# A change to a kernel

A Trainium2 kernel in raw Bass. Each change is traced through the code before it is run; then its result is given, and at the end why.

## The inputs

From the reference program:

~~~python
D_MODEL = 1024
BATCH = 1
SEQ = 256
DEPTH = 2
CTX_LEN = 256
GRID_W = 64
HG_HEADS = 4
HG_DK = 128
HG_DV = 128
HG_WIDTH = HG_HEADS * HG_DK
POOL_WINDOWS = (2, 4, 8, 16)
POOL_GROUPS = len(POOL_WINDOWS)
POOL_WIDTH = 512
POOL_GD = POOL_WIDTH // POOL_GROUPS
D_FF = 2816
CHUNK = 64
N_MOD = 9
EPS = 1e-6
IN_SIZES = (HG_WIDTH, HG_WIDTH, HG_WIDTH, HG_HEADS * HG_DV, HG_HEADS * HG_DV, POOL_WIDTH, D_MODEL, D_MODEL)
IN_COLS = sum(IN_SIZES)
IN_SPLITS = tuple(int(s) for s in np.cumsum(IN_SIZES)[:-1])
kernel_name = 'hgrn2_pool_macaron_hybrid'
_drawn_inputs = setup_inputs
def setup_inputs(seed: int = 0) -> dict:
    key = jax.random.key(seed)
    ks = jax.random.split(key, 19)
    nrm = lambda k, shape, s: jax.random.normal(k, shape, jnp.float32) * s
    return {
        'x': nrm(ks[0], (BATCH, SEQ, D_MODEL), 1.0),
        'c': nrm(ks[1], (BATCH, D_MODEL), 1.0),
        'ctx': nrm(ks[2], (BATCH, CTX_LEN, D_MODEL), 1.0),
        'c_ctx': nrm(ks[3], (D_MODEL,), 1.0),
        'ada_w': nrm(ks[4], (DEPTH, D_MODEL, N_MOD * D_MODEL), D_MODEL ** -0.5),
        'ada_b': nrm(ks[5], (DEPTH, N_MOD * D_MODEL), 0.02),
        'norm_w': 1.0 + nrm(ks[6], (DEPTH, 3, D_MODEL), 0.02),
        'ffn_wg': nrm(ks[7], (DEPTH, 2, D_MODEL, D_FF), D_MODEL ** -0.5),
        'ffn_wu': nrm(ks[8], (DEPTH, 2, D_MODEL, D_FF), D_MODEL ** -0.5),
        'ffn_wd': nrm(ks[9], (DEPTH, 2, D_FF, D_MODEL), D_FF ** -0.5),
        'w_in': nrm(ks[10], (DEPTH, D_MODEL, IN_COLS), D_MODEL ** -0.5),
        'lower_bounds': nrm(ks[11], (2, DEPTH, HG_WIDTH), 0.5),
        'hg_norm_w': 1.0 + nrm(ks[12], (DEPTH, HG_HEADS * HG_DV), 0.02),
        'pool_w': nrm(ks[13], (DEPTH, POOL_GROUPS, POOL_GD, POOL_GD), POOL_GD ** -0.5),
        'pool_scale': 1.0 + nrm(ks[14], (DEPTH, POOL_WIDTH), 0.02),
        'w_branch_a': nrm(ks[15], (DEPTH, HG_HEADS * HG_DV, D_MODEL), (HG_HEADS * HG_DV) ** -0.5),
        'w_branch_b': nrm(ks[16], (DEPTH, POOL_WIDTH, D_MODEL), POOL_WIDTH ** -0.5),
        'w_out': nrm(ks[17], (DEPTH, D_MODEL, D_MODEL), D_MODEL ** -0.5),
        'final_norm_w': 1.0 + nrm(ks[18], (D_MODEL,), 0.02),
    }
def setup_inputs(seed=0):
    import zlib
    import numpy as np
    out = dict(_drawn_inputs(seed))
    spreads = {}
    factors = {'ctx': 5.795,
     'c_ctx': 4.887,
     'norm_w': 2.801,
     'lower_bounds': 8.0,
     'hg_norm_w': 8.0,
     'pool_scale': 6.244,
     'final_norm_w': 2.903}
    for name, (base, spread) in spreads.items():
        noise = np.random.default_rng([zlib.crc32(name.encode()), seed]).standard_normal(out[name].shape)
        drawn = base * np.exp(spread * noise) if base else spread * noise
        out[name] = __import__('jax').numpy.asarray(drawn.astype(out[name].dtype))
    for name, factor in factors.items():
        out[name] = (out[name] * factor).astype(out[name].dtype)
    return out
~~~

## The kernel

This version passes the check below. Parts that the changes do not touch are left out, as marked.

~~~python
from contextlib import ExitStack
import numpy as np
import concourse.bass as bass
import concourse.mybir as mybir
from concourse.alu_op_type import AluOpType as ALU
ACT = mybir.ActivationFunctionType
F32 = mybir.dt.float32
F32R = mybir.dt.float32r
BF16 = mybir.dt.bfloat16
U8 = mybir.dt.uint8
P = 128
D = 1024
ND = D // P
TOK = 256
ALL = 2 * TOK
NLAYER = 2
NMOD = 9
NF = 2816 // P
PARTS = (8, 8, 6)
NH = 4
NG = 4
WINDOWS = (2, 4, 8, 16)
GRID_W = 64
EPS = 1e-6
UNIT = 1024
RING = 4
AHEAD = 3
START = 2 * ND
NLEVEL = 7
STEP_CROSS, STEP_STATE = NLEVEL + 1, NLEVEL + 2
NSTEP = NLEVEL + 3
FFN_UNITS = 2 * NF + len(PARTS) * ND
MIX_UNITS = 4 + 4 + 3 * 6 + 6 + 2 * ND + ND
LAYER_UNITS = 2 * FFN_UNITS + MIX_UNITS
N_UNITS = START + NLAYER * LAYER_UNITS
FFN_ADA = NF + 2 * ND
N_ADA = NLAYER * NMOD * ND - START
C_NORM = 0
C_ADAB = C_NORM + NLAYER * 3 * ND
C_HGW = C_ADAB + NLAYER * NMOD * ND
C_PSC = C_HGW + NLAYER * NH
C_LB = C_PSC + NLAYER * NG
C_FIN = C_LB + 2 * NLAYER * NH
N_COLS = C_FIN + ND
def ffn_base(layer, which):
    return START + layer * LAYER_UNITS + which * (FFN_UNITS + MIX_UNITS)
def mix_base(layer):
    return START + layer * LAYER_UNITS + FFN_UNITS
def ada_plan():
    plan, at = {}, 0
    for key, n in (((0, "ffn0"), FFN_ADA), ((0, "mix"), ND + 4), ((0, "ffn1"), FFN_ADA),
                   ((1, "ffn0"), FFN_ADA), ((1, "mix"), 2)):
        plan[key] = (at, n)
        at += n
    assert at == N_ADA
    return plan
ADA = ada_plan()
def program(nc, resid_in, c_in, c_cols_in, cols_in, poolw_in, box_in, masks_in, ident_in, weights, adaw, out):
    with ExitStack() as stack:
        sem = lambda name: stack.enter_context(nc.semaphore(name))
        at = [16640]
        def sb(name, shape, dt=F32, where=None):
            size = int(np.prod(shape[1:])) * mybir.dt.size(dt)
            offset = at[0] if where is None else where
            if where is None:
                at[0] += (size + 31) // 32 * 32
            return nc.alloc_sbuf_tensor_at(name, list(shape), dt, offset=offset), offset
        raw, raw_at = sb("raw", [P, RING, UNIT])
        w_lo, _ = sb("w_lo", [P, RING, ND, P], F32R, raw_at)
        w_hi, _ = sb("w_hi", [P, RING, ND, P], F32R)
        ada_raw, _ = sb("ada_raw", [P, 2, D])
        silu_c, _ = sb("silu_c", [P, 2, D])
        junk, _ = sb("junk", [P, 2, D], BF16)
        u_hi, u_hi_at = sb("u_hi", [P, ND, ALL], F32R)
        u_lo, _ = sb("u_lo", [P, ND, ALL], F32R)
        h, _ = sb("h", [P, ND, ALL])
        hid_hi, hid_hi_at = sb("hid_hi", [P, 8, ALL], F32R)
        hid_lo, hid_lo_at = sb("hid_lo", [P, 8, ALL], F32R)
        a_hi, a_lo = hid_hi[:, 0:4, :], hid_lo[:, 0:4, :]
        p_hi, p_lo = hid_hi[:, 4:8, :], hid_lo[:, 4:8, :]
        box = [sb(f"box{s}", [P, 2, NG, TOK], F32, at_)[0]
               for s, at_ in enumerate((hid_hi_at + 8192, hid_lo_at + 8192))]
        S, T, A, AX, scan_at = [], [], [], [], []
        for par in range(2):
            t, where = sb(f"S{par}", [P, 4, ALL])
            scan_at.append(where)
            S.append(t)
            T.append(sb(f"T{par}", [P, 2, ALL])[0])
            A.append(sb(f"A{par}", [P, 2, 2 * TOK])[0])
            AX.append(sb(f"AX{par}", [P, 2, TOK])[0])
        v, v_at = sb("v", [P, 4, NH * P])
        masks_f, _ = sb("masks_f", [P, NLEVEL, P], F32, v_at)
        gs, _ = sb("gs", [P, 2, ALL])
        sig_a, sig_a_at = sb("sig_a", [P, ND, ALL])
        m_hi, _ = sb("m_hi", [P, ND, ALL], F32R, scan_at[0])
        m_lo, _ = sb("m_lo", [P, ND, ALL], F32R, sig_a_at)
        silu_t, _ = sb("silu_t", [P, 2, ALL], F32, scan_at[0])
        hid_t, _ = sb("hid_t", [P, 2, ALL], F32, scan_at[0] + 4096)
        pv, _ = sb("pv", [P, 4, NG * P], F32, scan_at[0])
        dpool, _ = sb("dpool", [P, NG, ALL], F32, scan_at[0] + 8192)
        sq, _ = sb("sq", [P, 2, ALL], F32, scan_at[1])
        sq_sum, _ = sb("sq_sum", [P, ALL], F32, scan_at[1] + 4096)
        diag, _ = sb("diag", [P, ALL // P, P], F32, scan_at[1] + 6144)
        norm_t, _ = sb("norm_t", [P, 4, ALL], F32, scan_at[1] + 8192)
        sig_b, _ = sb("sig_b", [P, 2, ALL], F32, scan_at[1])
        mix_t, _ = sb("mix_t", [P, 2, 2, ALL], F32, scan_at[1] + 4096)
        start_w = [sb(f"start_w{n}", [P, START // 2, UNIT], F32, at_)[0] for n, at_ in enumerate((u_hi_at, hid_hi_at))]
        start_rows, _ = sb("start_rows", [P, 4, 512], F32, scan_at[1] + 8192)
        head_t, _ = sb("head_t", [P, 2, ALL])
        r_cols, _ = sb("r_cols", [P, 2, ALL // P])
        c_cols, _ = sb("c_cols", [P, ND, 2])
        cols, _ = sb("cols", [P, N_COLS])
        mod, _ = sb("mod", [P, 2, NLAYER * NMOD * ND])
        scale_c, _ = sb("scale_c", [P, 2, ND])
        shift_c, _ = sb("shift_c", [P, 2, ND])
        gate_c, _ = sb("gate_c", [P, 2, ND])
        lb_e, _ = sb("lb_e", [P, 4, NLAYER * 2 * NH])
        lb, _ = sb("lb", [P, 2, NLAYER, NH])
        one_lb, _ = sb("one_lb", [P, 2, NLAYER, NH])
        masks, _ = sb("masks", [P, NLEVEL, P], U8)
        ident, _ = sb("ident", [P, P])
        ones, _ = sb("ones", [P, P])
        eps_c, _ = sb("eps_c", [P, 1])
        sqrt_junk, _ = sb("sqrt_junk", [P, 1])
        poolw, _ = sb("poolw", [P, NG, P])
        assert at[0] <= 229344, at[0]
        bank = [stack.enter_context(nc.psum_tensor(f"bank{i}", [P, 512], F32)) for i in range(8)]
# ... lines 128 to 131 left out
        s_used = sem("units_multiplied")
# ... lines 133 to 156 left out
        s_uhi = sem("u_hi_ready")
        s_ulo = sem("u_lo_ready")
        s_chain = sem("vector_chain")
        s_proj = sem("projection_out")
        s_vout = sem("v_out")
        s_sga = sem("sig_a_out")
        s_prep = sem("operands_ready")
        s_score = sem("scored")
        s_merge = sem("merged")
        s_cross = sem("cross_copied")
        s_av = sem("head_out")
        s_hsq = sem("head_squared")
        s_x1 = sem("head_weighted")
        s_hss = sem("head_total")
# ... lines 171 to 180 left out
        s_pmm = sem("pool_products")
        s_phi = sem("p_hi_ready")
        s_plo = sem("p_lo_ready")
        s_sgb = sem("sig_b_out")
        s_mt = sem("merge_a")
        s_mg = sem("branches_merged")
        s_fin = sem("out_rows")
        s_out = sem("out_stored")
        def view(t, offset, *dims):
            whole = t[:]
            return bass.AP(whole.tensor, offset, [[whole.ap[0][0], P]] + [list(x) for x in dims])
        def streams(ntok):
            return range(ntok // TOK)
        def span(s):
            return slice(s * TOK, (s + 1) * TOK)
        block = stack.enter_context(nc.Block())
        @block.sync
        def _(sp):
            sp.dma_start(c_cols[:], c_cols_in).then_inc(s_ccland, 16)
            for k in range(ND):
                sp.dma_start(start_w[k // 4][:, 2 * (k % 4):2 * (k % 4) + 2, :],
                             weights[2 * k:2 * k + 2].rearrange("a p n -> p a n")).then_inc(s_start[k], 16)
                if k == ND // 2:
                    sp.dma_start(h[:], resid_in).then_inc(s_hland, 16)
            for u in range(RING):
                sp.dma_start(raw[:, u, :], weights[START + u]).then_inc(s_raw[u], 16)
            with sp.Fori(START // RING + 1, N_UNITS // RING) as i:
                for j in range(RING):
                    sp.wait_ge(s_used, i * RING + (j - RING + 1))
                    sp.dma_start(raw[:, j, :], weights[bass.ds(i * RING + j, 1)].rearrange("a p n -> (a p) n")
                                 ).then_inc(s_raw[j], 16)
            for d in range(ND):
                sp.wait_ge(s_fin, d + 1)
                sp.dma_start(out[:, d, :], sig_a[:, d, 0:TOK]).then_inc(s_out, 16)
            sp.wait_ge(s_out, 16 * ND)
        @block.gpsimd
        def _(pool):
            pool.memset(ones[:], 1.0).then_inc(s_const, 1)
            pool.memset(eps_c[:], EPS).then_inc(s_const, 1)
            pool.wait_ge(s_diag, 1)
            pool.dma_start(silu_c[:], c_in.partition_broadcast(P)).then_inc(s_cland, 16)
            for n in range(2):
                pool.dma_start(ada_raw[:, n, :], adaw[n]).then_inc(s_aland[n], 16)
            pool.dma_start(masks_f[:], masks_in).then_inc(s_mland, 16)
            def load(first, count):
                with pool.Fori(first // 2, (first + count) // 2) as i:
                    for j in range(2):
                        pool.wait_ge(s_ada, i * 4 + 2 * j)
                        pool.dma_start(ada_raw[:, j, :], adaw[bass.ds(i * 2 + j, 1)].rearrange("a p n -> (a p) n")
                                       ).then_inc(s_aland[j], 16)
            def mixer_tables(layer):
                pool.wait_ge(s_used, mix_base(layer))
                if layer:
                    pool.wait_ge(s_pmm, NG * layer)
                for s in range(2):
                    pool.dma_start(box[s][:], box_in[s]).then_inc(s_box, 16)
                pool.dma_start(poolw[:], poolw_in[layer]).then_inc(s_box, 16)
            load(2, ADA[(0, "mix")][0] - 2)
            mixer_tables(0)
            load(ADA[(0, "mix")][0], ADA[(1, "mix")][0] - ADA[(0, "mix")][0])
            mixer_tables(1)
            load(*ADA[(1, "mix")])
        @block.tensor
        def _(pe):
            def half(ps, slot, k0, k1, hi, lo, unit_wait, chunk_wait=None, done=False, start=None, stop=None):
                if unit_wait is not None:
                    pe.wait_ge(s_lo, unit_wait - START)
                for k in range(k0, k1):
                    if chunk_wait is not None:
                        pe.wait_ge(chunk_wait[0], chunk_wait[1] + k + 1)
                    first = k == k0 if start is None else start and k == k0
                    last = k == k1 - 1 if stop is None else stop and k == k1 - 1
                    pe.matmul(ps, w_hi[:, slot, k, :], hi(k), start=first, stop=False)
                    pe.matmul(ps, w_hi[:, slot, k, :], lo(k), start=False, stop=False)
                    mm = pe.matmul(ps, w_lo[:, slot, k, :], hi(k), start=False, stop=last)
                if done:
                    mm.then_inc(s_used, 1)
            def totals(ps, squares, nt):
                for t in range(nt // P):
                    mm = pe.matmul(ps[:, t:t + 1], squares[:, t * P:(t + 1) * P], ones[:, 0:1],
                                   start=True, stop=True)
                return mm
            def start_columns():
                pe.wait_ge(s_load, 32)
                for b in range(START):
                    if b % 4 == 0:
                        pe.wait_ge(s_rows, b // 4 + 1)
                    mm = pe.matmul(bank[6][:, 2 * b:2 * b + 2], start_rows[0:2, b // 4, b % 4 * P:(b % 4 + 1) * P],
                                   ident[0:2, 0:2], start=True, stop=True)
                mm.then_inc(s_cols, 1)
            def norm_total(n):
                nt = norm_tok(n)
                pe.wait_ge(s_sqs, (ND + 1) * (n + 1))
                totals(bank[4], sq_sum, nt).then_inc(s_ssq, 1)
                if n == 0:
                    start_columns()
                pe.wait_ge(s_diag, n + 1)
                pe.matmul(bank[5][:, 0:nt], ones[:], view(diag, 0, [1, nt]), start=True, stop=True).then_inc(s_bc, 1)
# ... lines 279 to 297 left out
                def up(i, b):
                    pe.wait_ge(s_up_free, i * 2 + (hid + b + 1))
                    for j in (2 * b, 2 * b + 1):
                        half(bank[j][:, 0:ntok], j, 0, ND, hi, lo, i * 4 + (base + j + 1), done=True)
# ... lines 302 to 318 left out
                    res += ND
            def scan_step(layer, head, step):
                n = layer * NH + head
                Sh = S[head % 2]
                ps = bank[6 if step == STEP_STATE else 4 + step % 2]
                pe.wait_ge(s_prep, NSTEP * n + step + 1)
                tiles = range(2 * (ffn_tok(layer, 1) // TOK))
                if step == STEP_STATE:
                    for a in range(2):
                        k0 = TOK + a * P
                        pe.matmul(ps[:, a * TOK:(a + 1) * TOK], Sh[:, 0, k0:k0 + P], Sh[:, 2, 0:TOK],
                                  start=True, stop=False)
                        mm = pe.matmul(ps[:, a * TOK:(a + 1) * TOK], Sh[:, 3, k0:k0 + P], Sh[:, 1, 0:TOK],
# ... lines 332 to 338 left out
                else:
                    for t in tiles:
                        if step == 0:
                            mm = pe.matmul(ps[:, t * P:(t + 1) * P], Sh[:, 2, t * P:(t + 1) * P],
                                           Sh[:, 1, t * P:(t + 1) * P], start=True, stop=True)
                            continue
                        hb = 1 << (step - 1)
                        for key, query, side in ((0, 2, hb), (3, 1, 0)):
                            cut = [2 * hb, P // (2 * hb)], [1, hb]
                            mm = pe.matmul(view(ps, t * P + side, *cut), Sh[:, key, t * P:(t + 1) * P],
                                           view(Sh, query * ALL + t * P + side, *cut), start=True, stop=True)
                mm.then_inc(s_score, 1)
            def head_out(layer, head):
                n = layer * NH + head
                par = head % 2
                vh = lambda tile: v[:, tile, head * P:(head + 1) * P]
                pe.wait_ge(s_merge, (NLEVEL + 1) * (n + 1))
                pe.wait_ge(s_cross, 2 * (n + 1))
                pe.wait_ge(s_proj, 6 * (n + 1))
                o = bank[7]
                for a in range(2):
                    pe.matmul(o[:, 0:TOK], vh(a), A[par][:, 0, a * TOK:(a + 1) * TOK], start=(a == 0), stop=False)
                for a in range(2):
                    mm = pe.matmul(o[:, 0:TOK], vh(2 + a), AX[par][:, a, :], start=False, stop=(a == 1))
                if ffn_tok(layer, 1) == ALL:
                    for a in range(2):
                        mm = pe.matmul(o[:, TOK:ALL], vh(2 + a), A[par][:, 1, a * TOK:(a + 1) * TOK],
                                       start=(a == 0), stop=(a == 1))
                mm.then_inc(s_av, 1)
            def head_total(layer, head):
                n = layer * NH + head
                pe.wait_ge(s_hsq, n + 1)
                totals(bank[6], head_t[:, 0, :], ffn_tok(layer, 1)).then_inc(s_hss, 1)
            def head_spread(layer, head):
                n = layer * NH + head
                nt = ffn_tok(layer, 1)
                pe.wait_ge(s_hdg, n + 1)
                pe.matmul(bank[6][:, 0:nt], ones[:], head_t[:, 0, 0:nt], start=True, stop=True).then_inc(s_hbc, 1)
            def natural(ps0, unit, j, ntile, half_of=(0, 2), u_wait=None):
                slot = unit % RING
# ... lines 379 to 502 left out
        def _(act):
            tables = [0]
            def split_next(base, i, j):
                act.wait_ge(s_used, i * 4 + (base + j - RING + 1) if i is not None else base + j - RING + 1)
                landed = (base + j - START) // RING + 1
                act.wait_ge(s_raw[j % RING], ((i + landed) if i is not None else landed) * 16)
                act.activation(view(w_hi, (j % RING) * UNIT, [1, UNIT]), raw[:, j % RING, :], ACT.Copy
                               ).then_inc(s_hi, 1)
            def square(n, i, d, res):
                nt = norm_tok(n)
                at4 = (lambda x: i * 4 + x) if i is not None else (lambda x: x)
                act.wait_ge(s_res, at4(4 + res + d + 1))
                if n or d:
                    act.wait_ge(s_sqs, at4((ND + 1) * n + d))
                src = h[:, bass.ds(at4(d), 1), 0:nt].rearrange("p a n -> p (a n)")
                act.activation(sq[:, d % 2, 0:nt], src, ACT.Square).then_inc(s_sq, 1)
            def load_sqrt():
                tables[0] += 1
                act.activation(sqrt_junk[:], eps_c[:], ACT.Sqrt).then_inc(s_table, 1)
                act.wait_ge(s_table, tables[0])
# ... lines 523 to 538 left out
            def ffn(layer, which, n_norm):
# ... lines 540 to 548 left out
                for part, n in enumerate(PARTS):
                    with act.Fori(0, n // 2) as i:
                        for b in range(2):
# ... lines 552 to 556 left out
                            act.activation(hid_hi[:, bass.ds(i * 2 + b, 1), 0:nt].rearrange("p a n -> p (a n)"),
                                           hid_t[:, b, 0:nt], ACT.Copy).then_inc(s_hid_hi, 1)
                    base += 2 * n
                    hid += n
# ... lines 561 to 576 left out
                    base += ND
            def proj(layer, head, which, ps, nt):
                par = head % 2
                if which == 0:
                    if layer * NH + head >= 2:
                        act.wait_ge(s_x1, layer * NH + head - 1)
                    act.activation(S[par][:, 1, 0:nt], ps[:, 0:nt], ACT.Silu).then_inc(s_proj, 1)
                elif which == 3:
                    act.activation(gs[:, par, 0:nt], ps[:, 0:nt], ACT.Silu).then_inc(s_proj, 1)
                else:
                    act.activation(T[par][:, which - 1, :], ps[:], ACT.Sigmoid).then_inc(s_proj, 1)
                    act.activation(S[par][:, 0 if which == 1 else 3, :], ps[:], ACT.Sigmoid, scale=-1.0
                                   ).then_inc(s_proj, 1)
            def head_std(n, nt):
                act.wait_ge(s_hss, n + 1)
                act.activation(r_cols[:, 1, 0:nt // P], bank[6][:, 0:nt // P], ACT.Sqrt, bias=eps_c[:],
                               scale=1.0 / P).then_inc(s_hstd, 1)
            def head_hi(layer, head, nt):
                act.wait_ge(s_at, layer * NH + head + 1)
                act.activation(a_hi[:, head, 0:nt], head_t[:, 1, 0:nt], ACT.Copy).then_inc(s_ahi, 1)
            def mixer(layer, n_norm):
                nt = ffn_tok(layer, 1)
                base = mix_base(layer)
                norm(n_norm)
                for j in range(4):
                    if j == 3:
                        split_next(base, None, j + AHEAD)
                        act.wait_ge(s_used, base + 4)
                        for t in range(4):
                            ins = act.activation(v[:, t, :], bank[t][:], ACT.Copy)
                        ins.then_inc(s_vout, 1)
                    else:
                        split_next(base, None, j + AHEAD)
                base += 4
                for j in range(4):
                    split_next(base, None, j + AHEAD)
                    act.wait_ge(s_used, base + j + 1)
                    proj(layer, 0, j, bank[4 + j], nt if j in (0, 3) else ALL)
                base += 4
                for head in range(NH):
                    n = layer * NH + head
                    par = head % 2
                    for piece in range(12):
                        j = piece // 2
                        if piece % 2:
                            split_next(base + j - (base + j) % 4, None, (base + j) % 4 + AHEAD)
                            act.wait_ge(s_used, base + j + 1)
                            if head < NH - 1:
                                if j < 4:
                                    proj(layer, head + 1, j, bank[j], nt if j in (0, 3) else ALL)
                                else:
                                    act.activation(sig_a[:, 2 * head + j - 4, 0:nt], bank[j - 4][:, 0:nt],
                                                   ACT.Sigmoid).then_inc(s_sga, 1)
                            elif j < 2:
                                act.activation(sig_a[:, 2 * head + j, 0:nt], bank[j][:, 0:nt], ACT.Sigmoid
# ... lines 632 to 634 left out
                        if piece == STEP_CROSS:
                            act.wait_ge(s_score, NSTEP * n + STEP_CROSS + 1)
                            for s in streams(nt):
                                ins = act.activation(A[par][:, s, P:3 * P], bank[4][:, span(s)], ACT.Copy)
                            ins.then_inc(s_cross, 1)
                        elif piece == STEP_STATE:
                            act.wait_ge(s_score, NSTEP * n + STEP_STATE + 1)
                            act.activation(AX[par][:], bank[6][:].rearrange("p (a t) -> p a t", a=2), ACT.Copy
                                           ).then_inc(s_cross, 1)
# ... lines 644 to 651 left out
                for t in range(nt // P):
                    ins = act.activation(pv[:, t, :], bank[t][:], ACT.Copy)
                ins.then_inc(s_pvo, 1)
                head_hi(layer, NH - 1, nt)
                for g in range(NG):
                    act.wait_ge(s_dmm, layer * NG + g + 1)
                    act.activation(dpool[:, g, 0:nt], bank[g][:, 0:nt], ACT.Copy).then_inc(s_dout, 1)
                psc = lambda g: cols[:, C_PSC + layer * NG + g:C_PSC + layer * NG + g + 1]
                for g in range(NG):
                    act.wait_ge(s_pmm, layer * NG + g + 1)
                    act.activation(p_hi[:, g, 0:nt], bank[4 + g][:, 0:nt], ACT.Copy, scale=psc(g)).then_inc(s_phi, 1)
                with act.Fori(0, ND // 2) as i:
                    for b in range(2):
                        split_next(base, i, 2 * b + AHEAD)
                        act.wait_ge(s_used, i * 4 + (base + 2 * b + 1))
                        act.wait_ge(s_mg, i * 2 + (layer * ND + b + 1))
                        act.activation(sig_b[:, b, 0:nt], bank[4 * b][:, 0:nt], ACT.Sigmoid).then_inc(s_sgb, 1)
                        split_next(base, i, 2 * b + AHEAD + 1)
                        act.wait_ge(s_mg, i * 2 + (layer * ND + b + 3))
                        act.activation(m_hi[:, bass.ds(i * 2 + b, 1), 0:nt].rearrange("p a n -> p (a n)"),
                                       sig_a[:, bass.ds(i * 2 + b, 1), 0:nt].rearrange("p a n -> p (a n)"), ACT.Copy
                                       ).then_inc(s_uhi, 1)
                base += 2 * ND
                load_sqrt()
                with act.Fori(0, ND // 4) as i:
                    for j in range(4):
                        split_next(base, i, j + AHEAD)
                        square(n_norm + 1, i, j, res_count(layer, 0) + len(PARTS) * ND)
# ... lines 680 to 697 left out
        def _(dve):
            chain = [0]
            def link(ins):
                chain[0] += 1
                ins.then_inc(s_chain, 1)
                dve.wait_ge(s_chain, chain[0])
            def split_lo(base, i, j):
                dve.wait_ge(s_hi, i * 4 + (base + j + 1 - START) if i is not None else base + j + 1 - START)
                dve.tensor_tensor(view(w_lo, (j % RING) * UNIT, [1, UNIT]), raw[:, j % RING, :],
                                  view(w_hi, (j % RING) * UNIT, [1, UNIT]).bitcast(F32), ALU.subtract
                                  ).then_inc(s_lo, 1)
            def ada_pair(pair, first):
                for j in range(2):
                    dve.wait_ge(s_aland[j], (pair + first // 2 + 1) * 16)
                    for s in range(2):
                        dve.wait_ge(s_ada, pair * 4 + (2 * (first + j) + s + 1))
                        dve.scalar_tensor_tensor(
                            out=junk[:, s, :], in0=ada_raw[:, j, :], scalar=1.0, in1=silu_c[:, s, :],
                            op0=ALU.mult, op1=ALU.mult,
                            accum_out=mod[:, s, bass.ds(pair * 2 + (START + first + j), 1)]).then_inc(s_ada, 1)
            def column(t, k, layer):
                return view(cols, C_ADAB + (layer * NMOD + k) * ND, [0, 2], [1, ND])
            def mod_of(layer, k):
                at0 = (layer * NMOD + k) * ND
                return mod[:, :, at0:at0 + ND]
            def norm_columns(layer, k0, norm_i):
                if layer or k0:
                    dve.wait_ge(s_ada, 2 + 2 * ((layer * NMOD + k0 + 2) * ND - START))
                link(dve.tensor_tensor(scale_c[:], mod_of(layer, k0 + 1), column(cols, k0 + 1, layer), ALU.add))
                link(dve.scalar_tensor_tensor(out=scale_c[:], in0=scale_c[:], scalar=1.0,
                                              in1=view(cols, C_NORM + (layer * 3 + norm_i) * ND, [0, 2], [1, ND]),
                                              op0=ALU.add, op1=ALU.mult))
                link(dve.tensor_tensor(shift_c[:], mod_of(layer, k0), column(cols, k0, layer), ALU.add))
            def gate_columns(layer, k, factor):
                dve.wait_ge(s_ada, 2 + 2 * ((layer * NMOD + k + 1) * ND - START))
                link(dve.tensor_tensor(gate_c[:], mod_of(layer, k), column(cols, k, layer), ALU.add))
                link(dve.tensor_scalar(gate_c[:], gate_c[:], factor, None, ALU.mult))
            def spread(std, into, offset, nt):
                link(dve.reciprocal(std, std))
                tiles = nt // P
                cell_at = bass.AP(std.tensor, std.offset, [list(std.ap[0]), [1, tiles], [0, P]])
                return dve.tensor_tensor(view(into, offset, [P, tiles], [1, P]),
                                         view(ident, 0, [0, tiles], [1, P]), cell_at, ALU.mult)
            def clear_sum(n):
                dve.memset(sq_sum[:, 0:norm_tok(n)], 0.0).then_inc(s_sqs, 1)
            def add_squares(n, i, d):
                nt = norm_tok(n)
                at4 = (lambda x: i * 4 + x) if i is not None else (lambda x: x)
                dve.wait_ge(s_sq, at4(ND * n + d + 1))
                dve.wait_ge(s_sqs, at4((ND + 1) * n + d + 1))
                dve.tensor_tensor(sq_sum[:, 0:nt], sq_sum[:, 0:nt], sq[:, d % 2, 0:nt], ALU.add).then_inc(s_sqs, 1)
# ... lines 749 to 762 left out
                def scaled(d):
                    for s in streams(nt):
                        ins = dve.scalar_tensor_tensor(out=norm_t[:, d % 4, span(s)], in0=h[:, d, span(s)],
                                                       scalar=scale_c[:, s, d:d + 1], in1=bank[5][:, span(s)],
                                                       op0=ALU.mult, op1=ALU.mult)
                    ins.then_inc(s_nt, 1)
# ... lines 769 to 781 left out
            def residual(d, ps, nt):
                for s in streams(nt):
                    hd = h[:, bass.ds(d, 1), span(s)].rearrange("p a n -> p (a n)")
                    ins = dve.scalar_tensor_tensor(
                        out=hd, in0=ps[:, span(s)],
                        scalar=gate_c[:, s, bass.ds(d, 1)], in1=hd, op0=ALU.mult, op1=ALU.add)
                ins.then_inc(s_res, 1)
# ... lines 789 to 853 left out
            def prepare_head(layer, head):
                par = head % 2
                n = layer * NH + head
                lb_of = lambda d: lb[:, d, layer, head:head + 1]
                one_of = lambda d: one_lb[:, d, layer, head:head + 1]
                dve.wait_ge(s_proj, 6 * n + 5)
                for d in range(2):
                    dve.tensor_scalar(T[par][:, d, :], T[par][:, d, :], one_of(d), lb_of(d), ALU.mult, ALU.add)
                    key = S[par][:, 3 * d, :]
                    ins = dve.tensor_scalar(key, key, one_of(d), None, ALU.mult)
                link(ins)
                nt = ffn_tok(layer, 1)
                dve.tensor_tensor(S[par][:, 2, 0:nt], S[par][:, 0, 0:nt], S[par][:, 3, 0:nt], ALU.add
                                  ).then_inc(s_prep, 1)
            def prepare_step(n, step):
                Sh, Th = S[n % 2], T[n % 2]
                nt = ffn_tok(n // NH, 1)
                if step == 1:
                    link(dve.tensor_tensor(Sh[:, 2, 0:nt], Sh[:, 1, 0:nt], Th[:, 0, 0:nt], ALU.mult))
                    dve.tensor_tensor(Sh[:, 1, 0:nt], Sh[:, 1, 0:nt], Th[:, 1, 0:nt], ALU.mult).then_inc(s_prep, 1)
                    return
                hb = 1 << (step - 2)
                nb = ALL // (2 * hb)
                def carry(array, arrays, side, tokens, d):
                    at0 = array * ALL + side * hb
                    cut = [ALL, arrays], [2 * hb, tokens // (2 * hb)]
                    t = view(Sh, at0, *cut, [1, hb])
                    return dve.tensor_tensor(t, t, view(Th, d * ALL + (1 - side) * hb, *cut, [0, hb]), ALU.mult)
                if nt == ALL:
                    carry(0, 2, 0, ALL, 0)
                else:
                    carry(0, 1, 0, ALL, 0)
                    carry(1, 1, 0, nt, 1)
                if nt == ALL:
                    ins = carry(2, 2, 1, ALL, 0)
                else:
                    carry(2, 1, 1, nt, 0)
                    ins = carry(3, 1, 1, ALL, 1)
                ins.then_inc(s_prep, 1)
            def double_totals(n, step):
                hb = 1 << (step - 2)
                dve.wait_ge(s_prep, NSTEP * n + step + 1)
                both = lambda side: view(T[n % 2], side * hb, [ALL, 2], [2 * hb, ALL // (2 * hb)])
                link(dve.tensor_tensor(both(0), both(0), both(1), ALU.mult))
            def head_diag(n, nt):
                dve.wait_ge(s_hstd, n + 1)
                spread(r_cols[:, 1, 0:nt // P], head_t, 0, nt).then_inc(s_hdg, 1)
            def head_gate(n, nt):
                dve.wait_ge(s_hbc, n + 1)
                dve.tensor_tensor(head_t[:, 1, 0:nt], head_t[:, 1, 0:nt], bank[6][:, 0:nt], ALU.mult
                                  ).then_inc(s_at, 1)
            def head_lo(layer, head, nt):
                dve.wait_ge(s_ahi, layer * NH + head + 1)
                dve.tensor_tensor(a_lo[:, head, 0:nt], head_t[:, 1, 0:nt], a_hi[:, head, 0:nt].bitcast(F32),
                                  ALU.subtract).then_inc(s_head, 1)
            def merge(layer, head, step):
                par = head % 2
                ns = ffn_tok(layer, 1) // TOK
                dst = view(A[par], 0, [2 * TOK, ns], [TOK + P, 2], [1, P])
                src = view(bank[4 + step % 2], 0, [2 * P, ns], [P, 2], [1, P])
                if step == 0:
                    dve.tensor_tensor(dst, src, view(ident, 0, [0, ns], [0, 2], [1, P]), ALU.mult).then_inc(s_merge, 1)
                else:
                    dve.copy_predicated(dst, view(masks, (step - 1) * P, [0, ns], [0, 2], [1, P]), src
                                        ).then_inc(s_merge, 1)
            def mixer(layer, n_norm):
# ... lines 920 to 929 left out
                base += 8
                prepare_head(layer, 0)
                for head in range(NH):
                    n = n0 + head
                    par = head % 2
                    for piece in range(12):
                        if piece % 2:
                            j = piece // 2
                            split_lo(base + j - (base + j) % 4, None, (base + j) % 4 + AHEAD)
                        if piece < NSTEP:
                            dve.wait_ge(s_score, NSTEP * n + piece + 1)
                            if piece < NSTEP - 1:
                                dve.wait_ge(s_prep, NSTEP * n + piece + 1)
                                if 1 <= piece <= NLEVEL + 1:
                                    dve.wait_ge(s_merge, (NLEVEL + 1) * n + piece)
                                prepare_step(n, piece + 1)
                            if piece <= NLEVEL:
                                merge(layer, head, piece)
                            if 1 <= piece <= NLEVEL:
                                double_totals(n, piece + 1)
                            if head and piece == 0:
                                head_diag(n - 1, nt)
                            if head and piece == 2:
                                head_gate(n - 1, nt)
                            if head and piece == 3:
                                head_lo(layer, head - 1, nt)
                        elif piece == NSTEP:
                            if head < NH - 1:
                                prepare_head(layer, head + 1)
                        else:
                            dve.wait_ge(s_av, n + 1)
                            dve.wait_ge(s_proj, 6 * (n + 1))
                            dve.wait_ge(s_hsq, n + 1)
                            hgw = cols[:, C_HGW + layer * NH + head:C_HGW + layer * NH + head + 1]
                            dve.scalar_tensor_tensor(out=head_t[:, 1, 0:nt], in0=bank[7][:, 0:nt], scalar=hgw,
                                                     in1=gs[:, par, 0:nt], op0=ALU.mult, op1=ALU.mult
                                                     ).then_inc(s_x1, 1)
# ... lines 967 to 970 left out
                psc = lambda g: cols[:, C_PSC + layer * NG + g:C_PSC + layer * NG + g + 1]
                for g in range(NG):
                    dve.wait_ge(s_phi, layer * NG + g + 1)
                    dve.scalar_tensor_tensor(out=p_lo[:, g, 0:nt], in0=bank[4 + g][:, 0:nt], scalar=psc(g),
                                             in1=p_hi[:, g, 0:nt].bitcast(F32), op0=ALU.mult, op1=ALU.subtract
                                             ).then_inc(s_plo, 1)
                with dve.Fori(0, ND // 2) as i:
                    for b in range(2):
                        split_lo(base, i, 2 * b + AHEAD)
                        split_lo(base, i, 2 * b + AHEAD + 1)
                        dve.wait_ge(s_used, i * 4 + (base + 2 * b + 2))
                        sa = sig_a[:, bass.ds(i * 2 + b, 1), 0:nt].rearrange("p a n -> p (a n)")
                        dve.tensor_tensor(mix_t[:, b, 0, 0:nt], sa, bank[4 * b + 1][:, 0:nt], ALU.mult)
                        dve.wait_ge(s_sgb, i * 2 + (layer * ND + b + 1))
                        dve.tensor_tensor(mix_t[:, b, 1, 0:nt], sig_b[:, b, 0:nt], bank[4 * b + 2][:, 0:nt],
                                          ALU.mult).then_inc(s_mt, 1)
                        dve.wait_ge(s_mt, i * 2 + (layer * ND + b + 1))
                        dve.tensor_tensor(sa, mix_t[:, b, 0, 0:nt], mix_t[:, b, 1, 0:nt], ALU.add).then_inc(s_mg, 1)
                        dve.wait_ge(s_uhi, i * 2 + (u_count(n_norm) + ND + b + 1))
                        dve.tensor_tensor(
                            m_lo[:, bass.ds(i * 2 + b, 1), 0:nt].rearrange("p a n -> p (a n)"), sa,
                            m_hi[:, bass.ds(i * 2 + b, 1), 0:nt].rearrange("p a n -> p (a n)").bitcast(F32),
                            ALU.subtract).then_inc(s_ulo, 1)
                    if layer == 0:
                        ada_pair(i, ada_at)
                base += 2 * ND
                gate_columns(layer, 5, 1.0)
                norm_columns(layer, 6, 2)
                clear_sum(n_norm + 1)
                with dve.Fori(0, ND // 4) as i:
                    for j in range(4):
                        dve.wait_ge(s_used, i * 4 + (base + j + 1))
                        residual(i * 4 + j, bank[4 + j], nt)
                        split_lo(base, i, j + AHEAD)
                        add_squares(n_norm + 1, i, j)
            dve.memset(scale_c[:], 0.0).then_inc(s_up_free, 2)
            dve.memset(shift_c[:], 0.0).then_inc(s_res, 4)
            dve.memset(gate_c[:], 0.0).then_inc(s_mg, 2)
            dve.memset(lb[:], 0.0).then_inc(s_ada, 2)
            dve.wait_ge(s_load, 32)
# ... lines 1011 to 1041 left out
def ffn_tok(layer, which):
    return TOK if layer == NLAYER - 1 and which == 1 else ALL
def hid_count(layer, which):
    return (2 * layer + which) * NF
def res_count(layer, which):
    return layer * (2 * len(PARTS) + 1) * ND + which * (len(PARTS) + 1) * ND
def norm_res(n):
    return res_count(n // 3, 0) + (0, len(PARTS) * ND, (len(PARTS) + 1) * ND)[n % 3]
def norm_tok(n):
    return ALL if n < 3 * NLAYER - 1 else TOK
def u_count(n):
    return ND * (n + n // 3 + (n % 3 == 2))
def kernel(x, c, ctx, c_ctx, ada_w, ada_b, norm_w, ffn_wg, ffn_wu, ffn_wd, w_in, lower_bounds,
# ... lines 1055 to 1062 left out
    def columns(w):
        return w.reshape(ND, P, -1, P).transpose(2, 1, 0, 3).reshape(-1, P, UNIT)
    def wide(w):
        return w.reshape(4, 2, P, 512).transpose(0, 2, 1, 3).reshape(4, P, UNIT)
# ... lines 1067 to 1097 left out
    def box_1d(n, w):
        m = np.zeros((n, n), np.float64)
        for i in range(n):
            lo, hi = max(i - w // 2, 0), min(i + w - w // 2, n)
            m[i, lo:hi] = 1.0 / (hi - lo)
        return m
# ... lines 1104 to 1119 left out
    for name, a in arrays.items():
        arrays[name] = a = np.ascontiguousarray(a)
        args.append(nc.dram_tensor(name, a.shape, mybir.dt.from_np(a.dtype), kind="ExternalInput").ap())
    out = nc.dram_tensor("out", (P, ND, TOK), F32, kind="ExternalOutput").ap()
# ... lines 1124 to 1127 left out
~~~

## The check

Each version is built for the chip and then run in the instruction-level simulator with its race detector on. The run must end, and the outputs must be finite and agree with the reference within bounds. A version can fail by a data race, a semaphore race, a deadlock, NaN or inf, wrong values, a read of memory that it has not written, or a refusal by the build. The simulator fills memory that was never written with NaN and refuses most reads of bytes that still belong to an earlier tile. The race detector takes semaphore waits and drains, with what follows from them, as order. Queue order serves between TensorE's matmuls and transposes, except in the row-tile case below; on another engine it does not order a compute instruction's write after an earlier compute instruction's read, whatever the distance. It also counts as data races, when nothing orders them, two engines on one PSUM bank and 32-partition quadrant, reads included; two matmuls from different row tiles of one tiling mode into one bank and quadrant; and two Pool instructions in which different Q7 cores both read or both write the same 16 partitions, the cores being counted from each operand's start partition. A wait on an engine's compute instruction covers its earlier compute instructions. Most reads of SBUF or PSUM bytes last written under another tensor's name are refused, padding included.

## Change 1, to the kernel above

~~~diff
--- before.py
+++ after.py
@@ -80,6 +80,7 @@
         p_hi, p_lo = hid_hi[:, 4:8, :], hid_lo[:, 4:8, :]
         box = [sb(f"box{s}", [P, 2, NG, TOK], F32, at_)[0]
                for s, at_ in enumerate((hid_hi_at + 8192, hid_lo_at + 8192))]
+        mixed, _ = sb("mixed", [P, 2, 2, ALL], F32, hid_hi_at + 8192)
         S, T, A, AX, scan_at = [], [], [], [], []
         for par in range(2):
             t, where = sb(f"S{par}", [P, 4, ALL])
@@ -161,6 +162,7 @@
         s_vout = sem("v_out")
         s_sga = sem("sig_a_out")
         s_prep = sem("operands_ready")
+        s_mix = sem("directions_mixed")
         s_score = sem("scored")
         s_merge = sem("merged")
         s_cross = sem("cross_copied")
@@ -229,17 +231,15 @@
                         pool.dma_start(ada_raw[:, j, :], adaw[bass.ds(i * 2 + j, 1)].rearrange("a p n -> (a p) n")
                                        ).then_inc(s_aland[j], 16)
             def mixer_tables(layer):
-                pool.wait_ge(s_used, mix_base(layer))
-                if layer:
-                    pool.wait_ge(s_pmm, NG * layer)
+                pool.wait_ge(s_score, NSTEP * (layer * NH + NH - 1) + NLEVEL + 1)
                 for s in range(2):
                     pool.dma_start(box[s][:], box_in[s]).then_inc(s_box, 16)
                 pool.dma_start(poolw[:], poolw_in[layer]).then_inc(s_box, 16)
-            load(2, ADA[(0, "mix")][0] - 2)
+            ahead = ADA[(0, "mix")][0] + 6
+            load(2, ahead - 2)
             mixer_tables(0)
-            load(ADA[(0, "mix")][0], ADA[(1, "mix")][0] - ADA[(0, "mix")][0])
+            load(ahead, N_ADA - ahead)
             mixer_tables(1)
-            load(*ADA[(1, "mix")])
         @block.tensor
         def _(pe):
             def half(ps, slot, k0, k1, hi, lo, unit_wait, chunk_wait=None, done=False, start=None, stop=None):
@@ -322,6 +322,8 @@
                 Sh = S[head % 2]
                 ps = bank[6 if step == STEP_STATE else 4 + step % 2]
                 pe.wait_ge(s_prep, NSTEP * n + step + 1)
+                if 1 <= step <= NLEVEL:
+                    pe.wait_ge(s_mix, NLEVEL * n + step)
                 tiles = range(2 * (ffn_tok(layer, 1) // TOK))
                 if step == STEP_STATE:
                     for a in range(2):
@@ -342,11 +344,9 @@
                             mm = pe.matmul(ps[:, t * P:(t + 1) * P], Sh[:, 2, t * P:(t + 1) * P],
                                            Sh[:, 1, t * P:(t + 1) * P], start=True, stop=True)
                             continue
-                        hb = 1 << (step - 1)
-                        for key, query, side in ((0, 2, hb), (3, 1, 0)):
-                            cut = [2 * hb, P // (2 * hb)], [1, hb]
-                            mm = pe.matmul(view(ps, t * P + side, *cut), Sh[:, key, t * P:(t + 1) * P],
-                                           view(Sh, query * ALL + t * P + side, *cut), start=True, stop=True)
+                        here = slice(t * P, (t + 1) * P)
+                        mm = pe.matmul(ps[:, here], mixed[:, step % 2, 0, here], mixed[:, step % 2, 1, here],
+                                       start=True, stop=True)
                 mm.then_inc(s_score, 1)
             def head_out(layer, head):
                 n = layer * NH + head
@@ -587,6 +587,15 @@
                     act.activation(T[par][:, which - 1, :], ps[:], ACT.Sigmoid).then_inc(s_proj, 1)
                     act.activation(S[par][:, 0 if which == 1 else 3, :], ps[:], ACT.Sigmoid, scale=-1.0
                                    ).then_inc(s_proj, 1)
+            def mix_directions(n, step, nt):
+                act.wait_ge(s_prep, NSTEP * n + step + 1)
+                act.wait_ge(s_score, NSTEP * n + step - 1)
+                hb = 1 << (step - 1)
+                for m, (array, other) in enumerate(((0, 3), (1, 2))):
+                    ins = act.activation(view(mixed, (step % 2 * 2 + m) * ALL, [2 * hb, nt // (2 * hb)], [hb, 2], [1, hb]),
+                                         view(S[n % 2], array * ALL, [2 * hb, nt // (2 * hb)],
+                                              [(other - array) * ALL + hb, 2], [1, hb]), ACT.Copy)
+                ins.then_inc(s_mix, 1)
             def head_std(n, nt):
                 act.wait_ge(s_hss, n + 1)
                 act.activation(r_cols[:, 1, 0:nt // P], bank[6][:, 0:nt // P], ACT.Sqrt, bias=eps_c[:],
@@ -620,6 +629,9 @@
                         j = piece // 2
                         if piece % 2:
                             split_next(base + j - (base + j) % 4, None, (base + j) % 4 + AHEAD)
+                        if piece < NLEVEL:
+                            mix_directions(n, piece + 1, nt)
+                        if piece % 2:
                             act.wait_ge(s_used, base + j + 1)
                             if head < NH - 1:
                                 if j < 4:
@@ -660,17 +672,25 @@
                 for g in range(NG):
                     act.wait_ge(s_pmm, layer * NG + g + 1)
                     act.activation(p_hi[:, g, 0:nt], bank[4 + g][:, 0:nt], ACT.Copy, scale=psc(g)).then_inc(s_phi, 1)
-                with act.Fori(0, ND // 2) as i:
-                    for b in range(2):
-                        split_next(base, i, 2 * b + AHEAD)
-                        act.wait_ge(s_used, i * 4 + (base + 2 * b + 1))
-                        act.wait_ge(s_mg, i * 2 + (layer * ND + b + 1))
-                        act.activation(sig_b[:, b, 0:nt], bank[4 * b][:, 0:nt], ACT.Sigmoid).then_inc(s_sgb, 1)
-                        split_next(base, i, 2 * b + AHEAD + 1)
-                        act.wait_ge(s_mg, i * 2 + (layer * ND + b + 3))
-                        act.activation(m_hi[:, bass.ds(i * 2 + b, 1), 0:nt].rearrange("p a n -> p (a n)"),
-                                       sig_a[:, bass.ds(i * 2 + b, 1), 0:nt].rearrange("p a n -> p (a n)"), ACT.Copy
-                                       ).then_inc(s_uhi, 1)
+                def merged_hi(d):
+                    act.wait_ge(s_mg, d + (layer * ND + 3))
+                    act.activation(m_hi[:, bass.ds(d, 1), 0:nt].rearrange("p a n -> p (a n)"),
+                                   sig_a[:, bass.ds(d, 1), 0:nt].rearrange("p a n -> p (a n)"), ACT.Copy
+                                   ).then_inc(s_uhi, 1)
+                def gate_b(i, b, before):
+                    split_next(base, i, 2 * b + AHEAD)
+                    act.wait_ge(s_used, i * 4 + (base + 2 * b + 1))
+                    act.wait_ge(s_mg, i * 2 + (layer * ND + b + 1))
+                    act.activation(sig_b[:, b, 0:nt], bank[4 * b][:, 0:nt], ACT.Sigmoid).then_inc(s_sgb, 1)
+                    if before is not None:
+                        merged_hi(before)
+                    split_next(base, i, 2 * b + AHEAD + 1)
+                gate_b(0, 0, None)
+                gate_b(0, 1, 0)
+                with act.Fori(1, ND // 2) as i:
+                    gate_b(i, 0, i * 2 - 1)
+                    gate_b(i, 1, i * 2)
+                merged_hi(ND - 1)
                 base += 2 * ND
                 load_sqrt()
                 with act.Fori(0, ND // 4) as i:
@@ -933,17 +953,22 @@
                     n = n0 + head
                     par = head % 2
                     for piece in range(12):
-                        if piece % 2:
-                            j = piece // 2
-                            split_lo(base + j - (base + j) % 4, None, (base + j) % 4 + AHEAD)
+                        j = piece // 2
+                        lo_next = lambda: split_lo(base + j - (base + j) % 4, None, (base + j) % 4 + AHEAD)
                         if piece < NSTEP:
-                            dve.wait_ge(s_score, NSTEP * n + piece + 1)
+                            if 1 <= piece <= NLEVEL:
+                                dve.wait_ge(s_mix, NLEVEL * n + piece)
+                            else:
+                                dve.wait_ge(s_score, NSTEP * n + piece + 1)
                             if piece < NSTEP - 1:
                                 dve.wait_ge(s_prep, NSTEP * n + piece + 1)
                                 if 1 <= piece <= NLEVEL + 1:
                                     dve.wait_ge(s_merge, (NLEVEL + 1) * n + piece)
                                 prepare_step(n, piece + 1)
+                            if piece % 2:
+                                lo_next()
                             if piece <= NLEVEL:
+                                dve.wait_ge(s_score, NSTEP * n + piece + 1)
                                 merge(layer, head, piece)
                             if 1 <= piece <= NLEVEL:
                                 double_totals(n, piece + 1)
@@ -957,6 +982,7 @@
                             if head < NH - 1:
                                 prepare_head(layer, head + 1)
                         else:
+                            lo_next()
                             dve.wait_ge(s_av, n + 1)
                             dve.wait_ge(s_proj, 6 * (n + 1))
                             dve.wait_ge(s_hsq, n + 1)
@@ -974,25 +1000,34 @@
                     dve.scalar_tensor_tensor(out=p_lo[:, g, 0:nt], in0=bank[4 + g][:, 0:nt], scalar=psc(g),
                                              in1=p_hi[:, g, 0:nt].bitcast(F32), op0=ALU.mult, op1=ALU.subtract
                                              ).then_inc(s_plo, 1)
-                with dve.Fori(0, ND // 2) as i:
-                    for b in range(2):
-                        split_lo(base, i, 2 * b + AHEAD)
-                        split_lo(base, i, 2 * b + AHEAD + 1)
-                        dve.wait_ge(s_used, i * 4 + (base + 2 * b + 2))
-                        sa = sig_a[:, bass.ds(i * 2 + b, 1), 0:nt].rearrange("p a n -> p (a n)")
-                        dve.tensor_tensor(mix_t[:, b, 0, 0:nt], sa, bank[4 * b + 1][:, 0:nt], ALU.mult)
-                        dve.wait_ge(s_sgb, i * 2 + (layer * ND + b + 1))
-                        dve.tensor_tensor(mix_t[:, b, 1, 0:nt], sig_b[:, b, 0:nt], bank[4 * b + 2][:, 0:nt],
-                                          ALU.mult).then_inc(s_mt, 1)
-                        dve.wait_ge(s_mt, i * 2 + (layer * ND + b + 1))
-                        dve.tensor_tensor(sa, mix_t[:, b, 0, 0:nt], mix_t[:, b, 1, 0:nt], ALU.add).then_inc(s_mg, 1)
-                        dve.wait_ge(s_uhi, i * 2 + (u_count(n_norm) + ND + b + 1))
-                        dve.tensor_tensor(
-                            m_lo[:, bass.ds(i * 2 + b, 1), 0:nt].rearrange("p a n -> p (a n)"), sa,
-                            m_hi[:, bass.ds(i * 2 + b, 1), 0:nt].rearrange("p a n -> p (a n)").bitcast(F32),
-                            ALU.subtract).then_inc(s_ulo, 1)
-                    if layer == 0:
+                def merged_lo(d):
+                    dve.wait_ge(s_uhi, d + (u_count(n_norm) + ND + 1))
+                    dve.tensor_tensor(
+                        m_lo[:, bass.ds(d, 1), 0:nt].rearrange("p a n -> p (a n)"),
+                        sig_a[:, bass.ds(d, 1), 0:nt].rearrange("p a n -> p (a n)"),
+                        m_hi[:, bass.ds(d, 1), 0:nt].rearrange("p a n -> p (a n)").bitcast(F32),
+                        ALU.subtract).then_inc(s_ulo, 1)
+                def merge_branches(i, b, before):
+                    split_lo(base, i, 2 * b + AHEAD)
+                    if before is not None:
+                        merged_lo(before)
+                    split_lo(base, i, 2 * b + AHEAD + 1)
+                    dve.wait_ge(s_used, i * 4 + (base + 2 * b + 2))
+                    sa = sig_a[:, bass.ds(i * 2 + b, 1), 0:nt].rearrange("p a n -> p (a n)")
+                    dve.tensor_tensor(mix_t[:, b, 0, 0:nt], sa, bank[4 * b + 1][:, 0:nt], ALU.mult)
+                    dve.wait_ge(s_sgb, i * 2 + (layer * ND + b + 1))
+                    dve.tensor_tensor(mix_t[:, b, 1, 0:nt], sig_b[:, b, 0:nt], bank[4 * b + 2][:, 0:nt],
+                                      ALU.mult).then_inc(s_mt, 1)
+                    dve.wait_ge(s_mt, i * 2 + (layer * ND + b + 1))
+                    dve.tensor_tensor(sa, mix_t[:, b, 0, 0:nt], mix_t[:, b, 1, 0:nt], ALU.add).then_inc(s_mg, 1)
+                    if b and layer == 0:
                         ada_pair(i, ada_at)
+                merge_branches(0, 0, None)
+                merge_branches(0, 1, 0)
+                with dve.Fori(1, ND // 2) as i:
+                    merge_branches(i, 0, i * 2 - 1)
+                    merge_branches(i, 1, i * 2)
+                merged_lo(ND - 1)
                 base += 2 * ND
                 gate_columns(layer, 5, 1.0)
                 norm_columns(layer, 6, 2)
~~~

### Trace

1. The hunks in order.
 - `mixed`, a [P,2,2,512] F32 tensor of 8192 bytes at `hid_hi_at + 8192`.
 - A new semaphore `s_mix`.
 - `mixer_tables` waits on `s_score`, and the Pool loads are regrouped around `ahead`.
 - `scan_step` waits on `s_mix` for steps 1..7 and does one matmul per tile from `mixed`.
 - ACT gains `mix_directions`, called at pieces 0..6.
 - The ACT merge loop is peeled into `gate_b` and `merged_hi`.
 - DVE head pieces wait on `s_mix` before `prepare_step`, and `split_lo` and the `s_score` wait move later.
 - The DVE merge loop is peeled into `merge_branches` and `merged_lo`.

2. Space: `mixed` fills bytes 8192..16383 of `hid_hi` (8*512*4 = 16384). It grows nothing and overlaps `box[0]` and `p_hi`, but not `a_hi` (`hid_hi[:, 0:4]`).

3. Is every byte of `mixed` written under its own name before PE reads it? The output pattern `[2hb, nt/2hb],[hb,2],[1,hb]` at offset `(step%2*2+m)*512` covers 0..nt-1 exactly. At hb=1, nt=512 it gives 256*2*1; at hb=64, 4*2*64. PE reads tiles up to nt. In layer 1, nt=256 and two tiles are read. Each pattern is partition plus three dims, the form that `carry` already uses. The source for m=0 starts at array 0 with step 1536+hb and ends at 3*512+nt-1, inside the 2048-element row. Covered.

4. Are the values the same? The old products paired key array 0 with query array 2 at side hb, and key 3 with query 1 at side 0. `mixed` takes keys from array 0 on side 0 and array 3 on side 1; queries come from array 1 on side 0 and array 2 on side 1. Side 0 key by side 1 query is 0x2, and side 1 key by side 0 query is 3x1. Same-side products differ, but these belong to other levels, and what smaller levels wrote there the merge at this level must keep. The mask contents are left out; the passing level order needs them to exclude same-side cells. The factors are sigmoids, Silu outputs and gates, so the unused products are finite.

5. Reuse of `mixed[step%2]`: the write at step 3 replaces what PE read at step 1. The wait `s_score >= 10n+2` covers steps 0 and 1. Step 7 waits for 10n+6, covering step 5. For head n, step 1 waits for 10n, which is all of the previous head. In head 0 the nearest earlier readers on PE are FFN matmuls, and ACT has passed `s_used, base + j + 1` inside the mixer. That increment sits on a later PE matmul, and matmuls complete in order.

6. May DVE overwrite S at piece 1 before PE step 1 has finished? PE step 1 reads only `mixed`. The S readers are ACT copies, and `s_mix >= 7n+1` follows the second copy, covering the first. At piece 7, `s_mix >= 7n+7` precedes `prepare_step(n, 8)`. Steps 0, 8 and 9 still read S on PE; pieces 0, 8 and 9 take the `else` wait on `s_score`. No race there.

7. Banks 4 and 5: step 3 writes bank 5, which merge 1 reads. `s_prep = 10n+4` comes from piece 2 after `s_merge >= 8n+2`, so merges 0 and 1 are done. For step 8 on bank 4, piece 7 waits for `s_merge >= 8n+7`, so merge 6 is done. Merge itself has its own `s_score` wait. The banks are safe.

8. ACT both reads S in `mix_directions` and writes it in `proj`; queue order does not protect that write after read. `proj` of head n+1 waits for `s_x1 >= n`. The x1 of head n-1 follows DVE's `s_mix` waits for that head, so the read of the same parity is ordered. The read of ACT's own `proj` result goes through `s_proj` and `s_prep`. `pv` writes S0 and `sig_b` writes S1 behind PE progress that itself waited on `s_mix`.

9. Can the head loop lock? At piece 1 ACT does `split_next`, then the mix for step 2, which needs `s_prep` 10n+3. DVE piece 1 posts that after `s_mix` 7n+1 (ACT piece 0) and merge 0 (PE step 0). DVE then does `lo_next`, whose `s_hi` preceded ACT's mix, then waits for score 1, which needs prep 10n+2 and mix 7n+1. At piece 6 ACT mixes step 7; at piece 7 DVE needs only that. At piece 9 `lo_next` follows score 9; it prepares unit base+7, beyond head n's six units. At piece 11 it precedes `s_av`. No cycle appears. The PE order inside `mixer` is left out.

10. Box load: layer 0 waits for `s_score >= 38`, which is head 3 through step 7, the last reader of `mixed`. For layer 1 the value is 78. It also lies behind layer 0's pool products in PE order, so the dropped `s_pmm` wait for `poolw` is replaced. `box[1]` on `hid_lo` had its FFN readers on PE earlier.

11. Does Pool block before the table load? ADA (0,"mix") starts at 38, so `ahead` = 44 and `load(2, 42)` runs i=1..21. Unit 43 needs `s_ada >= 86`, which is 42 units consumed. Layer 0 plans 12 mixer units, of which the printed merge loop takes 8 as i=0..3. The other four are consumed in left-out DVE lines (920 to 929 or 967 to 970). If before the heads, 38+4 = 42 units suffice exactly, and two more wait in slots. If after the heads but before the `s_phi` wait, they also do not need the tables. Units 42 and 43 are the two ahead; unit 44 is first needed by the second printed pair. In ada_pair(1), that wait comes after the pool products.

12. Second load: `load(44, 84)` runs i=22..63. Unit 127 needs `s_ada >= 254`, which is 126 consumed, reached at the end of (1,"ffn0"): 38+12+38+38 = 126. So `mixer_tables(1)` is reached without needing layer 1's mixer, whose two units are already loaded.

13. Merge loop on ACT: gates run for d=0, 1, then i=1..3. `merged_hi` runs for 0, then 1..6, then 7. d=1 comes from i=1 (`i * 2 - 1`), and d=6 from i=3. `s_mg >= d+layer*8+3` means merge d is done, counting the initial 2. `split_next` is called 16 times, as before.

14. DVE side: `merged_lo(d)` waits for `s_uhi` of d, which follows `s_mg` of d, so its read of `sa` is ordered. `m_lo` lies on `sig_a`, but only column d is overwritten, after ACT's read of it. `mix_t[:, b]` is rewritten at d+2, and `merged_lo(d)` inside d+1 has waited past the add that read it. `clear_sum` overlaps `mix_t` and follows `merged_lo(7)`.

15. Lock test at d=3: ACT gate 3 needs unit 6 and merge 1. It then does `merged_hi(2)`, needing merge 2. DVE merge 3 does split_lo of unit 9, which is ready at the start of gate 3, then `merged_lo(2)`, then unit 10. PE unit 6 was split at merge 1 and unit 7 at merge 2. PE's bank waits here are left out; the `s_mg` increments keep their meaning.

16. The riskiest new access is the box DMA over `mixed`, closed by `pool.wait_ge(s_score, NSTEP * (layer * NH + NH - 1) + NLEVEL + 1)`. The remaining doubt is where the hidden four ada units and PE's table wait sit. No fault shows in the printed lines, so a pass is forecast.

Verdict before the run: it passes the check (chance of passing: 88 in 100).

### Result

The version passed the check.

## Why change 1 passed

A near version deadlocked:

~~~text
DeadlockException: Deadlock detected!
simulate(): machine quiescent with 6 timeline(s) still parked — deadlock:
  Core 0: DVE waits for ACT, ACT waits for DVE.
  The program has branches, so an instruction said to be still to come may never run.
  Core 0: DVE is stuck at I-10413 (TensorTensor, kernel.py:725): hi_ready (Sem112) is 79 and must be >= 80. ACT I-7050 (Activation, kernel.py:509) would add 1, but comes 4 instructions after I-7045, where ACT is stuck; 152 more instructions would add to it.
[cut]
~~~

From that version to this one:

~~~diff
--- before.py
+++ after.py
@@ -628,8 +628,9 @@
                     for piece in range(12):
                         j = piece // 2
+                        if piece % 2:
+                            split_next(base + j - (base + j) % 4, None, (base + j) % 4 + AHEAD)
                         if piece < NLEVEL:
                             mix_directions(n, piece + 1, nt)
                         if piece % 2:
-                            split_next(base + j - (base + j) % 4, None, (base + j) % 4 + AHEAD)
                             act.wait_ge(s_used, base + j + 1)
                             if head < NH - 1:
@@ -953,7 +954,6 @@
                     par = head % 2
                     for piece in range(12):
-                        if piece % 2:
-                            j = piece // 2
-                            split_lo(base + j - (base + j) % 4, None, (base + j) % 4 + AHEAD)
+                        j = piece // 2
+                        lo_next = lambda: split_lo(base + j - (base + j) % 4, None, (base + j) % 4 + AHEAD)
                         if piece < NSTEP:
                             if 1 <= piece <= NLEVEL:
@@ -966,4 +966,6 @@
                                     dve.wait_ge(s_merge, (NLEVEL + 1) * n + piece)
                                 prepare_step(n, piece + 1)
+                            if piece % 2:
+                                lo_next()
                             if piece <= NLEVEL:
                                 dve.wait_ge(s_score, NSTEP * n + piece + 1)
@@ -981,4 +983,5 @@
                                 prepare_head(layer, head + 1)
                         else:
+                            lo_next()
                             dve.wait_ge(s_av, n + 1)
                             dve.wait_ge(s_proj, 6 * (n + 1))
~~~

The easiest break is the handshake at odd pieces of the head loop. The code makes both queues wait in order. `mix_directions(n, piece + 1, nt)` needs `s_prep` at 10n+piece+2, which DVE posts from `prepare_step(n, piece + 1)`. DVE's `split_lo` needs `s_hi` from ACT's `split_next` of the same piece.

In the near version ACT mixed before `split_next`, and DVE ran `split_lo` before `prepare_step`, so each queue held back what the other waited for. The message says `hi_ready` is 79 and must be 80, with ACT stuck four instructions before the increment. In layer 0, head 0, piece 1, base − START = 68+8 = 76, and 76+0+3+1 = 80. The stuck pair is therefore likely DVE's `split_lo` at piece 1 and ACT's wait for `s_prep` 3. The message names neither the piece nor ACT's semaphore.

The passing version puts `split_next` ahead of the mix and `lo_next()` behind `prepare_step`. Each of these orders alone cuts this two-queue cycle on paper; neither was run alone. DVE's `s_mix` wait at piece 1 needs only ACT's piece 0.

`mixed` is kept safe by `act.wait_ge(s_score, NSTEP * n + step - 1)`, and the boxes over it by the Pool wait for 38 and 78.

On a chip. No chip run of this version is shown, and a pass in the simulator leaves that open.

The trace in hindsight. The forecast was right. Step 9 decided it: ACT does `split_next` before the mix, DVE posts `s_prep` 10n+3 before `lo_next`, so no cycle. One phrase there is false: "at piece 7 DVE needs only that". DVE at piece 7 also waits for `s_prep` 10n+8, `s_merge` 8n+7, `s_hi` from ACT's piece 7 and `s_score` 10n+8; all are reachable. The counts 38, 78, 86, 254 and 126 recount correctly. Steps 4, 11 and 15 rested partly on left-out lines: the mask contents, the place of four ada units, and PE's bank waits. The pass settles those doubts for the simulator: values agree and the run ends.

To carry over. When a new cross-engine handshake joins a loop where two in-order queues already exchange another one, write both queues' waits and increments for one odd and one even piece, and check that the two queues do not each wait for an increment that the other posts only behind its own wait.
